# A change to a kernel

A Trainium2 kernel in Tile. Each change is traced through the code before it is run; then its result is given, and at the end why.

## The inputs

From the reference program:

~~~python
D_MODEL = 1024
BATCH = 1
SEQ = 512
DEPTH = 2
N_MIXERS = 2
EPS = 1e-6
HYENA_ORDER = 2
HYENA_EMB_DIM = 33
HYENA_BANDS = (HYENA_EMB_DIM - 1) // 2
HYENA_FILTER_HIDDEN = 64
HYENA_SHORT_CONV = 3
HYENA_FAST_DECAY_PCT = 0.3
HYENA_SLOW_DECAY_PCT = 1.5
HYENA_DECAY_TARGET = 1e-2
HYENA_N_DIRS = 2
MLA_HEADS = 8
QK_NOPE = 128
QK_ROPE = 64
V_HEAD = 128
Q_LORA = 256
KV_LORA = 128
ROPE_THETA = 10000.0
Q_BLOCK = 128
SOFTMAX_SCALE = 1.0 / math.sqrt(QK_NOPE + QK_ROPE)
N_EXPERTS = 16
EXPERT_FF = 1024
EC_CAPACITY_FACTOR = 2
kernel_name = 'hybrid_hyena_mla_ecmoe_encoder'
~~~

The reference program's inputs, by name, type and shape:

~~~text
x: float32 [1, 512, 1024]
c: float32 [1, 1024]
positions: int32 [1, 512]
ada_w: float32 [2, 1024, 6144]
ada_b: float32 [2, 6144]
norm_mix_g: float32 [2, 1024]
norm_ffn_g: float32 [2, 1024]
hy_w_in: float32 [1, 1024, 3072]
hy_b_in: float32 [1, 3072]
hy_conv_w: float32 [1, 3, 3072]
hy_conv_b: float32 [1, 3072]
hy_f_w1: float32 [1, 33, 64]
hy_f_b1: float32 [1, 64]
hy_f_w2: float32 [1, 64, 64]
hy_f_b2: float32 [1, 64]
hy_f_w3: float32 [1, 64, 2048]
hy_f_freq: float32 [1, 64]
hy_f_bias: float32 [1, 1, 1024]
hy_w_out: float32 [1, 1024, 1024]
hy_b_out: float32 [1, 1024]
mla_w_in: float32 [1, 1024, 448]
mla_q_norm_g: float32 [1, 256]
mla_w_qb: float32 [1, 256, 1536]
mla_kv_norm_g: float32 [1, 128]
mla_w_kvb: float32 [1, 128, 2048]
mla_w_out: float32 [1, 1024, 1024]
moe_w_router: float32 [2, 1024, 16]
moe_w_gate: float32 [2, 16, 1024, 1024]
moe_w_up: float32 [2, 16, 1024, 1024]
moe_w_down: float32 [2, 16, 1024, 1024]
final_norm_g: float32 [1024]
~~~

## The kernel

This version passes the check below. Parts that the changes do not touch are left out, as marked.

~~~python
import math
from contextlib import ExitStack
import concourse.bass as bass
import concourse.tile as tile
from concourse import mybir
from concourse.masks import make_identity
FT = mybir.dt.float32
FR = mybir.dt.float32r
BF16 = mybir.dt.bfloat16
I32 = mybir.dt.int32
U32 = mybir.dt.uint32
AF = mybir.ActivationFunctionType
OP = mybir.AluOpType
AX = mybir.AxisListType
P = 128
D = 1024
T = 512
NC = T // P
KD = D // P
HL = 512
EPS = 1e-6
NE = 16
CAP = 64
FF = 1024
HEADS = 8
SM_SCALE = 1.0 / math.sqrt(192.0)
TWO_PI = 2.0 * math.pi
MAGIC = 12582912.0
PI_A = 6.28125
PI_B = TWO_PI - PI_A
def build(tc, ins, out, dbg=None):
    nc = tc.nc
    ctx = ExitStack()
    with ctx:
        _build(ctx, tc, nc, ins, out, dbg)
def _build(ctx, tc, nc, I, out, dbg):
    V, S, G, TE = nc.vector, nc.scalar, nc.gpsimd, nc.tensor
    per = ctx.enter_context(tc.tile_pool(name="per", bufs=1))
    big = ctx.enter_context(tc.tile_pool(name="big", bufs=17))
    med = ctx.enter_context(tc.tile_pool(name="med", bufs=4))
    t2p = ctx.enter_context(tc.tile_pool(name="t2p", bufs=13))
    sm = ctx.enter_context(tc.tile_pool(name="sm", bufs=1))
    psp = ctx.enter_context(tc.tile_pool(name="psp", bufs=8, space=bass.MemoryType.PSUM))
    def slot(shape, name, dt=FT):
        return big.tile(shape, dt, name=name, tag="S")
    def t2(name, shape=None, dt=FT):
        return t2p.tile(shape or [P, HL], dt, name=name, tag="t2")
    def t4(shape, name):
        return med.tile(shape, FT, name=name, tag="t4")
    def bank(name="bk"):
        return psp.tile([P, HL], FT, name=name, tag="bk")
    def tap(name, ap):
        if dbg and name in dbg:
            nc.sync.dma_start(dbg[name], ap)
    def dram(name):
        return I[name]
    TT = V.tensor_tensor
    load = nc.sync.dma_start
    def split(hi, lo, src):
        S.copy(hi, src)
        TT(lo, src, hi.bitcast(FT), op=OP.subtract)
    def mm3(ps, terms):
        n = len(terms)
        for i, (ah, al, bh, bl) in enumerate(terms):
            TE.matmul(ps, ah, bh, start=(i == 0), stop=False)
            TE.matmul(ps, ah, bl, start=False, stop=False)
            TE.matmul(ps, al, bh, start=False, stop=(i == n - 1))
    def dview(name):
        return dram(name)[0].rearrange("(p o) -> p o", o=1)
    zf = t2("zf")
    load(zf[0:33, :], dram("k_zf"))
    wf = sm.tile([64, 3, 64], FT, name="wf")
    load(wf[0:33, 0, :], dram("hy_f_w1")[0])
    fb = sm.tile([P, 3], FT, name="fb")
# ... lines 75 to 94 left out
    def ada_load(l, g, k):
        w_v = dram("ada_w")[l].rearrange("(k p) n -> p k n", p=P)
        w = slot([P, 2048], "ada_w")
        load(w, w_v[:, k, g * 2048:(g + 1) * 2048])
        ada_q.append((l, g, k, w))
    dl = slot([P, D], "dl")
    load(dl, dram("k_delta").rearrange("(o n) -> o n", o=1).to_broadcast([P, D]))
    tq = sm.tile([P, 4], FT, name="tq")
    load(tq, dram("k_tq"))
    ada_load(0, 0, 0)
    fbias = per.tile([P, D], FT, name="fbias", tag="gbc")
    load(fbias[0:1], dram("hy_f_bias")[0])
    x_sb = per.tile([P, NC, D], FT, name="x_sb")
# ... lines 108 to 111 left out
    pos_i = sm.tile([4, P], I32, name="pos_i")
# ... lines 113 to 122 left out
    wrs = per.tile([P, 2, KD, NE], FT, name="wrs")
    ivf = sm.tile([P, 32], FT, name="ivf")
    Cm, Sm, IC, IS = (dft[:, i] for i in range(4))
    def late_loads():
        load(dft[:, 2:4], dram("k_dft")[2:4].rearrange("s r q m -> q s r m"))
        for l in range(2):
            load(wrs[:, l], dram("moe_w_router")[l].rearrange("(k p) e -> p k e", p=P))
        load(ivf, dram("k_invf").rearrange("(o n) -> o n", o=1).to_broadcast([P, 32]))
    ident = per.tile([P, P], FT, name="ident")
    make_identity(nc, ident)
    half = per.tile([P, NC], FT, name="half")
    V.memset(half, -0.5)
    iota1 = per.tile([P, CAP], FT, name="iota1")
    G.iota(iota1, pattern=[[1, CAP]], base=1, channel_multiplier=0, allow_small_or_imprecise_dtypes=True)
    ones = per.tile([P, P], FT, name="ones")
    V.memset(ones, 1.0)
    ones_b = per.tile([P, P], BF16, name="ones_b")
    V.memset(ones_b, 1.0)
    tri0 = t2("tri0", [P, P])
    G.iota(tri0, pattern=[[1, P]], base=0, channel_multiplier=-1, allow_small_or_imprecise_dtypes=True)
    tri_b = per.tile([P, P], BF16, name="tri_b")
    V.tensor_scalar(tri_b, tri0, 0.0, None, op0=OP.is_ge)
    sel16 = per.tile([P, NE], FT, name="sel16")
# ... lines 146 to 148 left out
    cols1 = per.tile([P, 120], FT, name="cols1")
    cols2 = per.tile([P, 43], FT, name="cols2")
    ab = per.tile([P, 96], FT, name="ab")
    pos_c = per.tile([P, NC], FT, name="pos_c")
# ... lines 153 to 157 left out
    gq = cols2[:, 40:42]
    gkv = cols2[:, 42:43]
    csr = per.tile([P, KD, 32], FT, name="csr")
    mods = {}
    def ada_step():
        l, g, k, w = ada_q.pop(0)
        if k == 0:
            ada_acc[l, g] = bank("ada")
        acc = ada_acc[l, g]
        for j in range(4):
            TE.matmul(acc[32 * j:32 * j + 32, :], csr[:, k, :], w[:, j * HL:(j + 1) * HL],
                      start=(k == 0), stop=(k == KD - 1))
        if k == KD - 1:
            row = t2("adarow")
            S.copy(row, acc)
            return lambda: ada_cols(l, g, row)
        return None
    def ada_cols(l, g, row):
        pt = bank("adat")
        for i in range(4):
            TE.transpose(pt[:, i * P:(i + 1) * P], row[:, i * P:(i + 1) * P], ident)
        col = per.tile([P, 4, 4], FT, name=f"mod{l}{g}")
        o = l * 48 + g * 16
        V.tensor_add(col, pt.rearrange("p (i j x) -> p j i x", i=4, x=32)[:, :, :, 0],
                     ab[:, o:o + 16].rearrange("p (j i) -> p j i", i=4))
        mods[l, g] = col.rearrange("p j i -> p (j i)")
    def bcast_cols(col8):
        dst = per.tile([P, D], FT, name="gbc", tag="gbc")
        for h in range(2):
            pb = bank("bc")
            for i in range(4):
                k = h * 4 + i
                dg = sm.tile([P, P], FT, name="dgp", tag="dgp", bufs=2)
                V.tensor_scalar(dg, ident, col8[:, k:k + 1], None, op0=OP.mult)
                TE.matmul(pb[:, i * P:(i + 1) * P], ones, dg, start=True, stop=True)
            S.copy(dst[:, h * HL:(h + 1) * HL], pb)
        return dst
    def scale_cols(col8, g, name):
        a = per.tile([P, KD], FT, name=name)
        V.scalar_tensor_tensor(a, col8, 1.0, g, op0=OP.add, op1=OP.mult)
        return a
    def rstd_of(src, n, width, name, late=False):
        ss = sm.tile([P, n], FT, name=name + "_ss")
        for c in range(n):
            scr = t2("scr").bitcast(BF16)
            S.activation(scr[:, 0:width], src(c), AF.Square, accum_out=ss[:, c:c + 1])
        def fin():
            r = sm.tile([P, n], FT, name=name + "_r")
            V.tensor_scalar(r, ss, 1.0 / width, EPS, op0=OP.mult, op1=OP.add)
            G.tensor_tensor(r, r, half[:, 0:n], op=OP.pow)
            return r
        return fin if late else fin()
    def diags(r, n):
        dg = t2("dg", [P, 4, P])
        for c in range(n):
            V.tensor_scalar(dg[:, c, :], ident, r[:, c:c + 1], None, op0=OP.mult)
        return dg
    def normed(r):
        xh = [slot([P, 2, D], "xh") for _ in range(2)]
        for c in range(NC):
            S.activation(xh[c // 2][:, c % 2, :], x_sb[:, c, :], AF.Copy, scale=r[:, c:c + 1])
        return xh
    def normed_T(xh):
        xT = [slot([P, 4, T], "xhT") for _ in range(2)]
        for k in range(KD):
            pt = bank("hmt")
            for c in range(NC):
                TE.transpose(pt[:, c * P:(c + 1) * P], xh[c // 2][:, c % 2, k * P:(k + 1) * P], ident)
            (V.tensor_copy if k % 2 else S.copy)(xT[k // 4][:, k % 4, :], pt)
        return xT
    def modulated(xT, A, B):
        hi = [slot([P, 4, T], "hmh", FR) for _ in range(2)]
        lo = [slot([P, 4, T], "hml", FR) for _ in range(2)]
        for k in range(KD):
            x_, h_, l_ = (t[k // 4][:, k % 4, :] for t in (xT, hi, lo))
            S.activation(h_, x_, AF.Identity, scale=A[:, k:k + 1], bias=B[:, k:k + 1])
            full = t2("hmf")
            (G if k in (3, 6) else V).tensor_scalar(full, x_, A[:, k:k + 1], B[:, k:k + 1], op0=OP.mult, op1=OP.add)
            if k:
                TT(*prev, op=OP.subtract)
            prev = (l_, full, h_.bitcast(FT))
        TT(*prev, op=OP.subtract)
        return lambda k: (hi[k // 4][:, k % 4, :], lo[k // 4][:, k % 4, :])
    def reduce_angle(dst, a, shift):
# ... lines 242 to 253 left out
    def f_layer(lhsT, rhs, i, n, dst):
        pb = bank("f")
        TE.matmul(pb[0:n, :], lhsT, rhs, start=True, stop=True)
        ang = t2("fang")
        V.tensor_scalar(ang[0:n], pb[0:n, :], fb[0:n, i:i + 1], fb[0:n, 2:3], op0=OP.add, op1=OP.mult)
        red = t2("fred")
        reduce_angle(red[0:n], ang[0:n], 0.0)
        S.activation(dst[0:n], red[0:n], AF.Sin)
    region = ExitStack()
    ET = mybir.EngineType
    region.enter_context(tc.manual_schedule(engines={ET.DVE, ET.Activation, ET.PE, ET.Pool}))
    h1 = t2("fh")
    f_layer(wf[0:33, 0, :], zf[0:33, :], 0, 64, h1)
    w3h = slot([P, 2048], "w3h", FR)
    w3l = slot([P, 2048], "w3l", FR)
    for h in range(2):
        s_ = slice(h * D, (h + 1) * D)
        S.copy(w3h[:, s_], w3r[:, s_])
        G.tensor_tensor(w3l[:, s_], w3r[:, s_], w3h[:, s_].bitcast(FT), op=OP.subtract)
    h2 = t2("fh")
    f_layer(wf[:, 1:3, :].rearrange("p a f -> p (a f)"), h1[0:64, :], 1, P, h2)
    b = bank()
    TE.transpose(b[:, 128:171], v2[0:43, :], ident[0:43, 0:43])
    V.tensor_copy(cols2, b[:, 128:171])
    hs = t2("fhs", None, FR)
    S.copy(hs, h2)
    TT(hs[64:128], h2[64:128], hs[64:128].bitcast(FT), op=OP.subtract)
    hfb = [[slot([P, 4, HL], f"hfb{d}{h}") for h in range(2)] for d in range(2)]
    decs = {}
    def decay(r):
        decs[r] = t4([P, D], "dec")
        S.activation(decs[r], dl, AF.Exp, scale=tq[:, r:r + 1])
    for r in (0, 2, 1, 3):
        decay(r)
    for r in (0, 2, 1, 3):
        for h in range(2):
            sl = slice(h * HL, (h + 1) * HL)
            pair = []
            for d in range(2):
                pb = bank("f3")
                ws_ = slice(d * D + h * HL, d * D + (h + 1) * HL)
                TE.matmul(pb, hs[:, r * P:(r + 1) * P], w3h[:, ws_], start=True, stop=False)
                TE.matmul(pb, hs[:, r * P:(r + 1) * P], w3l[:, ws_], start=False, stop=True)
                dst = t2("fd") if r % 2 == 0 else hfb[d][h][:, r, :]
                V.tensor_mul(dst, pb, decs[r][:, sl])
# ... lines 299 to 302 left out
            if r % 2 == 0:
                G.tensor_tensor(hfb[0][h][:, r, :], pair[0], pair[1], op=OP.add)
                G.tensor_tensor(hfb[1][h][:, r, :], pair[0], pair[1], op=OP.subtract)
        if r == 2:
            x_rstd = rstd_of(lambda c: x_sb[:, c, :], NC, D, "xn", late=True)
            S.activation(csr, cols2[:, 0:8, None].to_broadcast([P, KD, 32]), AF.Silu)
    r0 = x_rstd()
# ... lines 310 to 318 left out
    w1b = per.tile([P, 24], FT, name="w1b")
    edge = per.tile([P, 24, 2], FT, name="edge")
# ... lines 321 to 326 left out
    NQ = 4
    QW = D // NQ
    def butterflies(b01, b23, dst, eng):
        cp = t2("ecp")
        S.copy(cp, b23)
        sm_, df = t2("bsum", [P, 2, 2, P]), t2("bdif", [P, 2, 2, P])
        TT(sm_.rearrange("p a s n -> p (a s n)"), b01, cp, op=OP.add)
        TT(df.rearrange("p a s n -> p (a s n)"), b01, cp, op=OP.subtract)
        TT(dst[:, 0], sm_[:, 0], sm_[:, 1], op=OP.add)
        TT(dst[:, 1], sm_[:, 0], sm_[:, 1], op=OP.subtract)
        bb, d = df[:, 0], df[:, 1]
        eng(dst[:, 2, 0], bb[:, 0], d[:, 1], op=OP.subtract)
        eng(dst[:, 2, 1], bb[:, 1], d[:, 0], op=OP.add)
        eng(dst[:, 3, 0], bb[:, 0], d[:, 1], op=OP.add)
        eng(dst[:, 3, 1], bb[:, 1], d[:, 0], op=OP.subtract)
    Ks = []
    def filter_chunk(ch, late=False):
        h, o = divmod(ch * P, HL)
        sl = slice(o, o + P)
        if ch % 2 == 0:
            Ks.append(slot([P, 2, 4, 2, P], "K"))
        pbs = [bank("ek") for _ in range(2)]
        for r in range(4):
            rb = (4 - r) % 4
            pc_, ps_ = (pbs[r // 2][:, (r % 2) * 256 + j * P:(r % 2) * 256 + (j + 1) * P] for j in range(2))
            if r % 2 == 0:
                TE.matmul(pc_, Cm[:, r, :], hfb[0][h][:, r, sl], start=True, stop=True)
                TE.matmul(ps_, Sm[:, r, :], hfb[1][h][:, r, sl], start=True, stop=True)
            else:
                TE.matmul(pc_, Cm[:, r, :], hfb[0][h][:, r, sl], start=True, stop=False)
                TE.matmul(pc_, Cm[:, rb, :], hfb[1][h][:, rb, sl], start=False, stop=True)
                TE.matmul(ps_, Sm[:, r, :], hfb[0][h][:, r, sl], start=True, stop=False)
                TE.matmul(ps_, Sn[:, rb, :], hfb[1][h][:, rb, sl], start=False, stop=True)
        tail = lambda K=Ks[-1]: butterflies(pbs[0], pbs[1], K[:, ch % 2], G.tensor_tensor)
        if late:
# ... lines 362 to 369 left out
    PRE = 4
    win_v = dram("hy_w_in")[0].rearrange("(k p) n -> p k n", p=P)
    todo = [(0, g, k) for k in range(KD) for g in (1, 2)] + [(1, 0, k) for k in range(KD)]
    def ada_more(n):
        for _ in range(n):
            if todo:
                ada_load(*todo.pop(0))
    def fill(n):
        for _ in range(n):
            if fins:
                fins.pop(0)()
            if ada_q:
                f = ada_step()
                if f:
                    fins.append(f)
    raws = {}
    order = [(2, 0), (1, 0), (0, 0), (2, 1), (1, 1), (0, 1), (2, 2), (1, 2), (2, 3), (1, 3), (0, 2), (0, 3)]
    def fetch_raw(n):
        while len(raws) < min(n, len(order)):
            o, q = order[len(raws)]
            w = slot([P, KD, QW], "win")
            load(w, win_v[:, :, o * D + q * QW:o * D + (q + 1) * QW])
            raws[o, q] = w
    def split_unit(o, q, i):
        ws = slot([P, 2, KD, P], "wsp", FR)
        src = raws[o, q][:, :, i * P:(i + 1) * P]
        S.copy(ws[:, 0], src)
        G.tensor_tensor(ws[:, 1], src, ws[:, 0].bitcast(FT), op=OP.subtract)
        return ws
    def conv_chunk(ws, cc, dst):
        pb = bank("u")
        mm3(pb, [(ws[:, 0, k], ws[:, 1, k], *hm(k)) for k in range(KD)])
        S.activation(dst, pb, AF.Identity, bias=w1b[:, cc:cc + 1], scale=cw[1][:, cc:cc + 1])
        V.scalar_tensor_tensor(dst[:, 1:T], pb[:, 0:T - 1], cw[0][:, cc:cc + 1], dst[:, 1:T], op0=OP.mult, op1=OP.add)
        V.scalar_tensor_tensor(dst[:, 0:T - 1], pb[:, 1:T], cw[2][:, cc:cc + 1], dst[:, 0:T - 1], op0=OP.mult, op1=OP.add)
        V.tensor_add(dst[:, 0:T:T - 1], dst[:, 0:T:T - 1], edge[:, cc, :])
    def z_T(z):
        pz = bank("pz")
        zv = z.rearrange("p (q r) -> p r q", r=4)
        for r in range(4):
            TE.transpose(pz[:, r * P:(r + 1) * P], zv[:, r, :], ident)
        zt = t2("zt", [P, 4, P])
        S.copy(zt.rearrange("p r n -> p (r n)"), pz)
        return zt
    def z_dft(ch, zt):
        eng = TT if ch >= 7 else G.tensor_tensor
        pbs = [bank("ez") for _ in range(2)]
        for r in range(4):
            for j, M in ((0, Cm), (1, Sm)):
                o = (r % 2) * 256 + j * P
                TE.matmul(pbs[r // 2][:, o:o + P], M[:, r, :], zt[:, r, :], start=True, stop=True)
        Pz = t4([P, 4, 2, P], "Pz")
        butterflies(pbs[0], pbs[1], Pz, TT)
        K = Ks[ch // 2][:, ch % 2]
# ... lines 424 to 427 left out
        TT(md, Pz[:, :, 1], K[:, :, 0], op=OP.mult)
        TT(ma, ma, mb, op=OP.subtract)
        TT(mc, mc, md, op=OP.add)
        for s_, y in ((mb, ma), (md, mc)):
            eng(s_[:, 0::2], y[:, 0::2], y[:, 1::2], op=OP.add)
            eng(s_[:, 1::2], y[:, 0::2], y[:, 1::2], op=OP.subtract)
        Gz = Pz
        for j, s_ in ((0, mb), (1, md)):
            eng(Gz[:, 0, j], s_[:, 0], s_[:, 2], op=OP.add)
            eng(Gz[:, 2, j], s_[:, 0], s_[:, 2], op=OP.subtract)
        eng(Gz[:, 1, 0], mb[:, 1], md[:, 3], op=OP.add)
        eng(Gz[:, 1, 1], md[:, 1], mb[:, 3], op=OP.subtract)
        eng(Gz[:, 3, 0], mb[:, 1], md[:, 3], op=OP.subtract)
        eng(Gz[:, 3, 1], md[:, 1], mb[:, 3], op=OP.add)
        return Gz
    yTs = []
    def inverse(ch, Gz, x0):
        if ch % 2 == 0:
            yTs.append(slot([P, 2, 2, T], "yT", FR))
        py = bank("py")
        for r in range(4):
            for g, M in ((0, IC), (1, IS)):
                TE.matmul(py[:, r * P:(r + 1) * P], Gz[:, r, g], M[:, r, :], start=(g == 0), stop=(g == 1))
        xv = x0.rearrange("p (q r) -> p r q", r=4)
        TT(xv, py.rearrange("p (r q) -> p r q", r=4), xv, op=OP.mult)
        split(yTs[ch // 2][:, ch % 2, 0], yTs[ch // 2][:, ch % 2, 1], x0)
    def add_gated(c, h, pb, g1bc):
        sl = slice(h * HL, (h + 1) * HL)
        tm = t2("tm")
        V.tensor_mul(tm, pb, g1bc[:, sl])
        V.tensor_add(x_sb[:, c, sl], x_sb[:, c, sl], tm)
    class OutProj:
        def __init__(self, w_dram, lhs, lo_eng):
            self.w_v = w_dram.rearrange("(k p) n -> p k n", p=P)
            self.raw, self.ws, self.lhs, self.lo = [], [], lhs, lo_eng
            self.pb = {}
        def fetch(self):
            a = len(self.raw)
            w = slot([P, 2, D], "wo")
            load(w, self.w_v[:, 2 * a:2 * a + 2, :])
            self.raw.append(w)
        def split(self):
            w = self.raw[len(self.ws)]
            h, lo = slot([P, 2, D], "woh", FR), slot([P, 2, D], "wol", FR)
            for i in range(2):
                S.copy(h[:, i], w[:, i])
                (TT if i else self.lo)(lo[:, i], w[:, i], h[:, i].bitcast(FT), op=OP.subtract)
            self.ws.append((h, lo))
        def part(self, c, h, a):
            if (c, h) not in self.pb:
                self.pb[c, h] = bank("po")
            pb = self.pb[c, h]
            wh, wl = self.ws[a]
            cs_, hs_ = slice(c * P, (c + 1) * P), slice(h * HL, (h + 1) * HL)
            for i in range(2):
                k = 2 * a + i
                ah, al = (t[:, cs_] for t in self.lhs(k))
                TE.matmul(pb, ah, wh[:, i, hs_], start=(k == 0), stop=False)
                TE.matmul(pb, ah, wl[:, i, hs_], start=False, stop=False)
                TE.matmul(pb, al, wh[:, i, hs_], start=False, stop=(k == KD - 1))
    CH = [(c, h) for c in range(NC) for h in range(2)]
    class WeightStream:
        def __init__(self, l):
            self.items = [(l, n, e, a) for e in range(NE) for n in ("moe_w_gate", "moe_w_up", "moe_w_down") for a in range(4)]
            self.tiles = []
        def fetch(self, n):
            while len(self.tiles) < min(n, len(self.items)):
                l, name, e, a = self.items[len(self.tiles)]
                src = dram(name)[l, e].rearrange("(k p) n -> p k n", p=P)
                if (e, name) == (NE - 1, "moe_w_down"):
                    w = slot([P, 4, HL], "w")
                    k0 = 4 * (a % 2)
                    load(w, src[:, k0:k0 + 4, (a // 2) * HL:(a // 2 + 1) * HL])
                else:
                    w = slot([P, 2, FF], "w")
                    load(w, src[:, 2 * a:2 * a + 2, :])
                self.tiles.append(w)
        def get(self, e, m):
            self.fetch((e * 3 + m + 1) * 4)
            ts = self.tiles[(e * 3 + m) * 4:(e * 3 + m) * 4 + 4]
            if (e, m) == (NE - 1, 2):
                return lambda k, h: ts[2 * h + k // 4][:, k % 4, :]
            return lambda k, h: ts[k // 2][:, k % 2, h * HL:(h + 1) * HL]
    def moe_prep(l, A2, B2):
        wra = t2("wra", [P, KD, 32])
        V.memset(wra, 0.0)
        TT(wra[:, :, 0:NE], wrs[:, l], A2[:, :, None].to_broadcast([P, KD, NE]), op=OP.mult)
        B2r = t4([P, KD, P], "B2r")
        V.tensor_copy(B2r, B2[:, :, None].to_broadcast([P, KD, P]))
        pbz = bank("rb")
        for k in range(KD):
            TE.matmul(pbz[:, 0:NE], B2r[:, k, :], wrs[:, l, k, :], start=(k == 0), stop=(k == KD - 1))
        rb = sm.tile([P, NE], FT, name="rbias")
        V.tensor_copy(rb, pbz[:, 0:NE])
        return wra, rb
    class Router:
        def __init__(self, l, A2, B2):
            self.l, self.A2, self.B2 = l, A2, B2
            self.wra, self.rb = moe_prep(l, A2, B2)
            self.ss = sm.tile([P, NC, 2], FT, name="xss")
            self.r = sm.tile([P, NC], FT, name="xn_r")
            self.lg = sm.tile([P, NC, NE], FT, name="lgt")
            self.cand, self.sorts = None, []
        def half(self, c, h):
            scr = t2("scr").bitcast(BF16)
            S.activation(scr[:, 0:HL], x_sb[:, c, h * HL:(h + 1) * HL], AF.Square, scale=1.0 / 32.0,
                         accum_out=self.ss[:, c, h:h + 1])
        def chunk(self, c):
            ss, r, lg = self.ss, self.r[:, c:c + 1], self.lg[:, c, :]
            if self.cand is None:
                self.cand = t2("cand")
                self.top = self.cand[0:NE, HL - CAP:HL]
            xT = t4([P, KD, P], "x1T")
            for kh in range(2):
                pt = bank("x1t")
                for i in range(4):
                    k = kh * 4 + i
                    TE.transpose(pt[:, i * P:(i + 1) * P], x_sb[:, c, k * P:(k + 1) * P], ident)
                (V.tensor_copy if kh else S.copy)(xT[:, 4 * kh:4 * kh + 4, :], pt.rearrange("p (i q) -> p i q", i=4))
            V.scalar_tensor_tensor(r, ss[:, c, 0:1], EPS, ss[:, c, 1:2], op0=OP.add, op1=OP.add)
            G.tensor_tensor(r, r, half[:, 0:1], op=OP.pow)
            pl = bank("lg")
            for rr in range(2):
                for j in range(4):
                    TE.matmul(pl[32 * j:32 * j + 32, 0:P], self.wra[:, rr * 4 + j, :], xT[:, rr * 4 + j, :],
                              start=(rr == 0), stop=(rr == 1))
            part = t2("lpart", [P, P])
            V.tensor_copy(part, pl[:, 0:P])
            TE.matmul(pl[:, P:P + NE], part, sel16, start=True, stop=True)
            V.scalar_tensor_tensor(lg, pl[:, P:P + NE], r, self.rb, op0=OP.mult, op1=OP.add)
            mx = sm.tile([P, 3], FT, name="lmx", tag="lmx", bufs=2)
            V.tensor_reduce(out=mx[:, 0:1], in_=lg, op=OP.max, axis=AX.X)
# ... lines 560 to 562 left out
            V.tensor_scalar(lg, lg, mx[:, 2:3], None, op0=OP.mult)
            TE.transpose(pl[0:NE, 2 * P:3 * P], lg, ident)
            o = (0, P, 2 * P + CAP, 0)[c]
            n = CAP if c else 0
            cand = self.cand[0:NE, o:o + n + P]
            V.tensor_copy(cand[:, n:], pl[0:NE, 2 * P:3 * P])
            o = (P, 2 * P + CAP, 0, HL - CAP)[c]
            self.sorts.append((self.cand[0:NE, o:o + CAP], cand))
        def sort(self):
            dst, cand = self.sorts.pop(0)
            for i in range(0, CAP, 8):
                V.max(out=dst[:, i:i + 8], in_=cand)
                if i + 8 < CAP:
                    V.match_replace(out=cand, in_to_replace=dst[:, i:i + 8], in_values=cand, imm_value=-1.0)
    def moe(rt, g2, ws, early, on_half, on_chunk):
        A2, B2, r, lg = rt.A2, rt.B2, rt.r, rt.lg
        pf = bank("pf")
        TE.transpose(pf[:, HL - NE:HL], rt.top[:, CAP - 1:CAP].to_broadcast([NE, P]), ident[0:NE, 0:NE])
        thr = pf[:, None, HL - NE:HL].to_broadcast([P, NC, NE])
        m2 = sm.tile([P, 2, NC, NE], BF16, name="m2")
        TT(m2[:, 0], lg, thr, op=OP.is_gt)
        TT(m2[:, 1], lg, thr, op=OP.is_equal)
        pv = pf[:, 0:2 * NC * NE].rearrange("p (s c e) -> p s c e", s=2, c=NC)
        TE.matmul(pv, tri_b, m2, start=True, stop=False)
        for c in range(1, NC):
            TE.matmul(pv[:, :, c:], ones_b, m2[:, :, 0:NC - c], start=False, stop=False)
        for c in range(NC):
            TE.matmul(pv[:, 1], ones_b, m2[:, 0, c:c + 1].to_broadcast([P, NC, NE]), start=False, stop=(c == NC - 1))
        sv2 = sm.tile([P, 2, NC, NE], FT, name="sv2")
# ... lines 592 to 596 left out
        def hots(dst, pr, f):
            for e in range(2):
                for c in range(NC):
                    V.tensor_scalar(dst[:, c, e, :], iota1, sv[:, c, 2 * pr + e:2 * pr + e + 1], f(c, 2 * pr + e),
                                    op0=OP.is_equal, op1=OP.mult)
            return dst
        def gather_hots(pr):
            return hots(t2("ohT", [P, NC, 2, CAP]), pr, lambda c, e: r[:, c:c + 1])
        def gather(q, ohT):
            pg = bank("pg")
            for c in range(NC):
                for kh in range(2):
                    TE.matmul(pg[64 * kh:64 * kh + 64, :], ohT[:, c, q, :], x_sb[:, c, kh * HL:(kh + 1) * HL],
                              start=(c == 0), stop=(c == NC - 1))
            xg = t2("xg")
            S.copy(xg[:, 0:256], pg[:, 0:256])
            V.tensor_copy(xg[:, 256:512], pg[:, 256:512])
            pt = bank("pgt")
            for i in range(4):
                TE.transpose(pt[:, i * P:(i + 1) * P], xg[:, i * P:(i + 1) * P], ident)
            xs = t2("xs", [P, KD, CAP])
            for i in range(4):
                for kh in range(2):
                    k, o = 4 * kh + i, i * P + 64 * kh
                    if kh:
                        V.tensor_scalar(xs[:, k, :], pt[:, o:o + 64], A2[:, k:k + 1], B2[:, k:k + 1], op0=OP.mult, op1=OP.add)
                    else:
                        S.activation(xs[:, k, :], pt[:, o:o + 64], AF.Identity, bias=B2[:, k:k + 1], scale=A2[:, k:k + 1])
            return xs
        def scatter_hots(pr):
            og = t4([P, NC, 4, CAP], "og")
            last = pr + 1 == NE // 2
            hots(og[:, :, 0:4:2] if last else og[:, :, 0:2], pr, lambda c, e: lg[:, c, e:e + 1])
# ... lines 630 to 635 left out
            for o0 in starts:
                po = bank("oh")
                for c in range(NC):
                    TE.transpose(po[:, c * P:(c + 1) * P], og[:, c, o0:o0 + 2].rearrange("p e s -> p (e s)"), ident)
                o = t2("oh")
                S.copy(o, po)
                oh.append(o)
            return oh
# ... lines 644 to 657 left out
        def hid_T(sg):
            ph = bank("ph")
            for i in range(4):
                TE.transpose(ph[:, i * P:(i + 1) * P], sg[:, i * P:(i + 1) * P], ident)
            hT = t2("hT", [P, 4, 2, CAP])
            S.copy(hT.rearrange("p i f c -> p (i f c)"), ph)
            return hT
        def down(e, q, hT, pye):
            wd = ws.get(e, 2)
            alone = e >= NE - 2
            kd = [(k, dh) for k in range(KD) for dh in range(2)]
            if alone:
                kd.sort(key=lambda t: (t[1], t[0]) if e == NE - 1 else (t[0] // 2, t[1], t[0]))
            for k, dh in kd:
                f, i = divmod(k, 4)
                po = 64 * (k % 2 if alone else q ^ dh)
                TE.matmul(pye[dh][po:po + 64, :], hT[:, i, f, :], wd(k, dh),
                          start=(k < 1 + alone), stop=(k > KD - 2 - alone))
        def scatter(pye, oh, last=None):
# ... lines 677 to 685 left out
            def scaled(dh):
                yes[dh] = t2("ye")
                V.tensor_mul(yes[dh], pye[dh], gb[0][:, dh * HL:(dh + 1) * HL])
            scaled(0)
            if not last:
                scaled(1)
            for c, dh in cd:
                if len(yes) < 2 and c == 2:
                    scaled(1)
                pb = bank("sc")
                TE.matmul(pb, oh[dh][:, c * P:(c + 1) * P], yes[dh], start=True, stop=True)
                sl = slice(dh * HL, (dh + 1) * HL)
                V.tensor_add(dst[c // 2][:, c % 2, sl], src[c // 2][:, c % 2, sl], pb)
                if last:
# ... lines 700 to 702 left out
        for pr in range(NE // 2):
# ... lines 704 to 725 left out
            ss = sm.tile([P, NC, 2], FT, name="xs2", tag="xs2", bufs=2)
            def lastc(c, dh):
                scr = t2("scr").bitcast(BF16)
                S.activation(scr[:, 0:HL], x_sb[:, c, dh * HL:(dh + 1) * HL], AF.Square, scale=1.0 / 32.0,
                             accum_out=ss[:, c, dh:dh + 1])
                if not dh:
                    on_half(c)
                else:
                    r = sm.tile([P, 1], FT, name="xr", tag="xr", bufs=4)
                    V.scalar_tensor_tensor(r, ss[:, c, 0:1], EPS, ss[:, c, 1:2], op0=OP.add, op1=OP.add)
                    G.tensor_tensor(r, r, half[:, 0:1], op=OP.pow)
                    on_chunk(c, r)
# ... lines 738 to 747 left out
    while ada_q:
        f = ada_step()
    t_ = filter_chunk(2, late=True)
    f()
    A1 = scale_cols(mods[0, 0][:, 8:16], gmix[0], "A1")
    t3_ = filter_chunk(3, late=True)
    hm = modulated(xT, A1, mods[0, 0][:, 0:8])
    t_()
# ... lines 756 to 761 left out
    def do_T(ch):
        zts[ch] = z_T(cvs.pop(ch))
    def do_dft(ch):
        Gzs[ch] = z_dft(ch, zts.pop(ch))
    def do_inv(ch):
        inverse(ch, Gzs.pop(ch), x0s.pop(ch))
    for ch in range(PRE, KD):
        tasks.append((ch - PRE, filter_chunk, ch))
    raw_pos = {k: i for i, k in enumerate(order)}
    for u, (o, q, i) in enumerate(units):
# ... lines 772 to 795 left out
        if u == 22:
            op0.split()
    op0.split()
    op0.fetch()
    op0.fetch()
# ... lines 801 to 805 left out
    g1bc = bcast_cols(mods[0, 1][:, 0:8])
    bo = t4([P, D], "bo")
    load(bo, dram("hy_b_out").to_broadcast([P, D]))
    A2 = scale_cols(mods[0, 2][:, 0:8], gffn[0], "A2")
# ... lines 810 to 813 left out
    for _, f, ch in tasks[:-1]:
        f(ch)
    op0.split()
    for c, h in CH[:4]:
        op0.part(c, h, 1)
    tasks[-1][1](tasks[-1][2])
    op0.split()
    V.tensor_mul(bo, bo, g1bc)
    for c in range(NC):
# ... lines 823 to 838 left out
    rt.chunk(NC - 1)
    for _ in range(2):
        rt.sort()
    tap("x1", x_sb)
    m10 = mods[1, 0]
    A1b = scale_cols(m10[:, 8:16], gmix[1], "A1b")
    win_s, wqs, xhs = [], [], []
    rots = []
    todo += [(1, g, k) for g in (1, 2) for k in range(KD)]
    def mla_early():
        stream0.fetch(16 * 12)
        raw = []
        for a in range(2):
            w = slot([P, 4, 448], "mwin")
            load(w, dram("mla_w_in")[0].rearrange("(k p) n -> p k n", p=P)[:, 4 * a:4 * a + 4, :])
            raw.append(w)
        ang = t2("ang", [P, NC, 32])
        for c in range(NC):
            V.tensor_scalar(ang[:, c, :], ivf, pos_c[:, c:c + 1], None, op0=OP.mult)
        angf = ang.rearrange("p c f -> p (c f)")
        rot = t2("rot", [P, 2, NC, 32])
        rots.extend((rot[:, 0], rot[:, 1]))
        for dst, sh in ((rot[:, 0], 0.0), (rot[:, 1], math.pi / 2)):
            df = dst.rearrange("p c f -> p (c f)")
            reduce_angle(df, angf, sh)
            S.activation(df, df, AF.Sin)
        raws.update(enumerate(raw))
    def mla_half(c):
        if c < NC - 1:
            return
        for a in range(2):
            w, h, lo = raws[a], slot([P, 4, 448], "mwh", FR), slot([P, 4, 448], "mwl", FR)
            for i in range(0, 4, 2):
                S.copy(h[:, i:i + 2], w[:, i:i + 2])
                (TT if i else G.tensor_tensor)(lo[:, i:i + 2], w[:, i:i + 2], h[:, i:i + 2].bitcast(FT), op=OP.subtract)
            win_s.append((h, lo))
    def mla_chunk(c, r):
        if c % 2 == 0:
            xhs.append(slot([P, 2, D], "xh"))
        xh = xhs[-1][:, c % 2, :]
        S.activation(xh[:, 0:HL], x_sb[:, c, 0:HL], AF.Copy, scale=r)
        V.tensor_scalar(xh[:, HL:], x_sb[:, c, HL:], r, None, op0=OP.mult)
    moe(rt, mods[0, 2][:, 8:16], stream0, mla_early, mla_half, mla_chunk)
    tap("x2", x_sb)
    sn, co = rots
    ada_more(4)
    wkv = slot([P, 2048], "mwkv")
    load(wkv, dram("mla_w_kvb")[0])
    for a in range(2):
        w = slot([P, 1536], "mwq")
        load(w, dram("mla_w_qb")[0][a * P:(a + 1) * P, :])
        wqs.append(w)
    xT = [slot([P, 4, T], "xhT") for _ in range(2)]
    for c in range(NC):
        for kh in range(2):
            pt = bank("hmt")
            for i in range(4):
                k = 4 * kh + i
                TE.transpose(pt[:, i * P:(i + 1) * P], xhs[c // 2][:, c % 2, k * P:(k + 1) * P], ident)
            (V.tensor_copy if kh else S.copy)(xT[kh][:, :, c * P:(c + 1) * P], pt.rearrange("p (i q) -> p i q", i=4))
    fill(2)
    hm = modulated(xT, A1b, m10[:, 0:8])
    fill(1)
    a_sb = slot([P, NC, 448], "a_sb")
    lat = slot([P, 3, T], "lat")
    vt = [slot([P, 2, D], "vt") for _ in range(2)]
    qps = [slot([P, 4, T], "qps", FR) for _ in range(2)]
    wv_v = wkv.rearrange("p (h s x) -> p h s x", h=8, s=2)[:, :, 1, :]
    kr = t2("kr", [P, NC, 2, 2, 32])
    qds, dgs = {}, {}
    def rope(dst, src, n, c):
        cb_ = co[:, c, None, None, :].to_broadcast([P, n, 2, 32])
        sb_ = sn[:, c, None, None, :].to_broadcast([P, n, 2, 32])
        tc_, ts_ = t2("rc", [P, HL // 64, 2, 32]), t2("rs", [P, HL // 64, 2, 32])
        TT(tc_[:, 0:n], src, cb_, op=OP.mult)
        TT(ts_[:, 0:n], src, sb_, op=OP.mult)
        TT(dst[:, :, 0], tc_[:, 0:n, 0], ts_[:, 0:n, 1], op=OP.subtract)
        TT(dst[:, :, 1], tc_[:, 0:n, 1], ts_[:, 0:n, 0], op=OP.add)
    def a_chunk(c):
        pb = bank("a")
        mm3(pb[:, 0:448], [(*(t[:, c * P:(c + 1) * P] for t in hm(k)), *(t[:, k % 4, :] for t in win_s[k // 4])) for k in range(KD)])
        S.copy(a_sb[:, c, :], pb[:, 0:448])
        st = sm.tile([P, 2], FT, name="lst", tag="lst", bufs=2)
        scr = t2("scr").bitcast(BF16)
        S.activation(scr[:, 0:256], a_sb[:, c, 0:256], AF.Square, scale=1.0 / 16.0, accum_out=st[:, 0:1])
        S.activation(scr[:, 0:128], a_sb[:, c, 256:384], AF.Square, scale=1.0 / 16.0, accum_out=st[:, 1:2])
        V.tensor_scalar(st[:, 0:1], st[:, 0:1], EPS, None, op0=OP.add)
        V.tensor_scalar(st[:, 1:2], st[:, 1:2], 2.0, EPS, op0=OP.mult, op1=OP.add)
        G.tensor_tensor(st, st, half[:, 0:2], op=OP.pow)
        dg = t2("dg", [P, 2, P])
        for i in range(2):
            V.tensor_scalar(dg[:, i, :], ident, st[:, i:i + 1], None, op0=OP.mult)
        dgs[c] = dg
        rope(kr[:, c, 0:1], a_sb[:, c, 384:448].rearrange("p (n s f) -> p n s f", n=1, s=2), 1, c)
        V.tensor_copy(kr[:, c, 1], kr[:, c, 0])
    def lat_chunk(c):
        pt = bank("lat")
        for i in range(3):
            TE.matmul(pt[:, i * P:(i + 1) * P], a_sb[:, c, i * P:(i + 1) * P], dgs[c][:, i // 2, :], start=True, stop=True)
        for i in range(3):
            V.tensor_scalar(lat[:, i, c * P:(c + 1) * P], pt[:, i * P:(i + 1) * P], (gq[:, 0:1], gq[:, 1:2], gkv)[i], None, op0=OP.mult)
    def v_chunk(c):
        for h in range(2):
            pb = bank("v")
            TE.matmul(pb.rearrange("p (h x) -> p h x", x=P), lat[:, 2, c * P:(c + 1) * P], wv_v[:, 4 * h:4 * h + 4, :], start=True, stop=True)
            S.copy(vt[c // 2][:, c % 2, h * HL:(h + 1) * HL], pb)
    def qpe_chunk(c):
        pb = bank("qpe")
        for k in range(2):
            pe_v = wqs[k].rearrange("p (h x) -> p h x", x=192)[:, :, 128:192]
            TE.matmul(pb.rearrange("p (h x) -> p h x", x=64), lat[:, k, c * P:(c + 1) * P], pe_v, start=(k == 0), stop=(k == 1))
        qr = t2("qr", [P, 8, 2, 32])
        rope(qr, pb.rearrange("p (n s f) -> p n s f", s=2, f=32), 8, c)
        qd = t4([P, 8, 2, 64], "qd")
        S.copy(qd, qr.rearrange("p n s f -> p n (s f)")[:, :, None, :].to_broadcast([P, 8, 2, 64]))
        qds[c] = qd
    def qpe_T(c):
        for g in range(2):
            pt = bank("qpt")
            for i in range(4):
                TE.transpose(pt[:, i * P:(i + 1) * P], qds[c][:, 4 * g + i].rearrange("p a f -> p (a f)"), ident)
            dst = qps[g][:, :, c * P:(c + 1) * P]
            pv = pt.rearrange("p (i q) -> p i q", i=4)
            S.copy(dst, pv)
            TT(dst[64:128], pv[64:128], dst[64:128].bitcast(FT), op=OP.subtract)
    a_chunk(0)
    ada_more(2)
    fill(1)
    a_chunk(1)
    junk = sm.tile([P, 1], FT, name="junk")
    S.activation(junk, half[:, 0:1], AF.Exp)
    lat_chunk(0)
    a_chunk(2)
    lat_chunk(1)
    v_chunk(0)
    a_chunk(3)
    lat_chunk(2)
    qpe_chunk(0)
    v_chunk(1)
    qpe_chunk(1)
    lat_chunk(3)
    fill(1)
    v_chunk(2)
    qpe_chunk(2)
    v_chunk(3)
    fill(1)
    qpe_chunk(3)
    def head_qk(hd):
        res = []
        pb = bank("qn")
        for k in range(2):
            TE.matmul(pb, wqs[k][:, hd * 192:hd * 192 + 128], lat[:, k, :], start=(k == 0), stop=(k == 1))
        res.append(pb)
        pb = bank("kn")
        TE.matmul(pb, wkv[:, hd * 256:hd * 256 + 128], lat[:, 2, :], start=True, stop=True)
        res.append(pb)
        out_ = []
        for pb in res:
            h, lo = t2("qkh", None, FR), t2("qkl", None, FR)
            split(h, lo, pb)
            out_ += [h, lo]
        return out_
    hqk = {0: head_qk(0)}
    qpe_T(0)
    qpe_T(1)
    pk = bank("kpe")
    for c in range(NC):
        TE.transpose(pk[:, c * P:(c + 1) * P], kr[:, c].rearrange("p n s f -> p (n s f)"), ident)
    kph, kpl = t2("kph", None, FR), t2("kpl", None, FR)
    split(kph, kpl, pk)
    qpe_T(2)
    qpe_T(3)
    fill(1)
    oT = []
    op1 = OutProj(dram("mla_w_out")[0], lambda k: (oT[k // 2][:, k % 2, 0], oT[k // 2][:, k % 2, 1]), G.tensor_tensor)
    stream1 = WeightStream(1)
    pTs = {}
    LOOK = 2
    def scores(i):
        hd, qc = divmod(i, NC)
        qs = slice(qc * P, (qc + 1) * P)
        qh, ql, kh, kl = hqk[hd]
        pb = bank("s")
        qp = qps[hd // 4][:, hd % 4, qs]
        TE.matmul(pb, qh[:, qs], kh, start=True, stop=False)
        TE.matmul(pb, qh[:, qs], kl, start=False, stop=False)
        TE.matmul(pb, ql[:, qs], kh, start=False, stop=False)
        TE.matmul(pb, qp, kph, start=False, stop=False)
        TE.matmul(pb, qp, kpl, start=False, stop=True)
        st = sm.tile([P, 3], FT, name="st", bufs=4)
        V.tensor_reduce(out=st[:, 0:1], in_=pb, op=OP.max, axis=AX.X)
        V.tensor_scalar(st[:, 0:1], st[:, 0:1], -SM_SCALE, None, op0=OP.mult)
        pe = t2("pe")
        S.activation(pe, pb, AF.Exp, scale=SM_SCALE, bias=st[:, 0:1], accum_out=st[:, 1:2])
        V.reciprocal(st[:, 2:3], st[:, 1:2])
        V.tensor_scalar(pe, pe, st[:, 2:3], None, op0=OP.mult)
        return pe
    def probs_T(i, pe):
        hd, qc = divmod(i, NC)
        if qc == 0:
            pTs[hd] = slot([P, NC, T], "pT")
        pt = bank("pt")
        for kc in range(NC):
            TE.transpose(pt[:, kc * P:(kc + 1) * P], pe[:, kc * P:(kc + 1) * P], ident)
        V.tensor_copy(pTs[hd][:, :, qc * P:(qc + 1) * P], pt.rearrange("p (i q) -> p i q", i=4))
    def values(hd):
        po = bank("o")
        for kc in range(NC):
            TE.matmul(po, vt[kc // 2][:, kc % 2, hd * P:(hd + 1) * P], pTs[hd][:, kc, :], start=(kc == 0), stop=(kc == NC - 1))
        if hd % 2 == 0:
            oT.append(slot([P, 2, 2, T], "oT", FR))
        split(oT[-1][:, hd % 2, 0], oT[-1][:, hd % 2, 1], po)
    pes = {}
    n = HEADS * NC
    for i in range(n + LOOK + 1):
        if i < n:
            if i % NC == 2 and i // NC + 1 < HEADS:
                hqk[i // NC + 1] = head_qk(i // NC + 1)
            ada_more(1)
            fill(1)
            pes[i] = scores(i)
        if i in (18, 27, 29):
            op1.fetch()
        if i in (19, 28, 30):
            op1.split()
        if i == 22:
            m11, m12 = mods[1, 1], mods[1, 2]
            A2b = scale_cols(m12[:, 0:8], gffn[1], "A2b")
            B2b = m11[:, 8:16]
            g1bc = bcast_cols(m11[:, 0:8])
            rt = Router(1, A2b, B2b)
        if i >= n:
            op1.part(*CH[i - n], 0)
        j = i - LOOK
        if 0 <= j < n:
            probs_T(j, pes.pop(j))
        j -= 1
        if j >= 0 and j % NC == NC - 1:
            if j == n - 1:
                for c, h in CH[LOOK + 1:4]:
                    op1.part(c, h, 0)
                for c, h in CH[:4]:
                    op1.part(c, h, 1)
            values(j // NC)
    op1.fetch()
    op1.split()
    for c, h in CH[:4]:
        op1.part(c, h, 2)
    for c, h in CH:
        for a in range(3 if (c, h) in CH[:4] else 0, 4):
            op1.part(c, h, a)
            if c > 1 and (h, a) == (0, 0):
                rt.chunk(c - 1)
                rt.sort()
        add_gated(c, h, op1.pb[c, h], g1bc)
        rt.half(c, h)
        if (c, h) == (1, 0):
            rt.chunk(0)
        if c == 1 and h:
            stream1.fetch(12)
    rt.chunk(NC - 1)
    for _ in range(2):
        rt.sort()
    tap("x3", x_sb)
    fgs = []
    o_v = out[0].rearrange("(c p) d -> p c d", p=P)
    def out_early():
        fg = t4([P, D], "fg")
        load(fg[0:1], dram("final_norm_g").rearrange("(o n) -> o n", o=1))
        for h in range(2):
            sl = slice(h * HL, (h + 1) * HL)
            pb = bank("fg")
            TE.matmul(pb, ones[0:1, :], fg[0:1, sl], start=True, stop=True)
            S.copy(fg[:, sl], pb)
        fgs.append(fg)
    def out_half(c):
        if c < 2:
            G.tensor_tensor(x_sb[:, c, 0:HL], x_sb[:, c, 0:HL], fgs[0][:, 0:HL], op=OP.mult)
    def out_chunk(c, r):
        for h in range(2):
            sl = slice(h * HL, (h + 1) * HL)
            if h == 0 and c < 2:
                S.activation(x_sb[:, c, sl], x_sb[:, c, sl], AF.Copy, scale=r)
            else:
                V.scalar_tensor_tensor(x_sb[:, c, sl], x_sb[:, c, sl], r, fgs[0][:, sl], op0=OP.mult, op1=OP.mult)
            load(o_v[:, c, sl], x_sb[:, c, sl])
    moe(rt, m12[:, 8:16], stream1, out_early, out_half, out_chunk)
def shape_constants():
    import numpy as np
    f32 = np.float32
    L = T
    th = math.pi * (2 * np.arange(P) + 1) / 1024.0
    n = 4 * np.arange(P)[None, :] + np.arange(4)[:, None]
    angle = n[:, :, None] * th[None, None, :]
    fwd_c, fwd_s = np.cos(angle), np.sin(angle)
    inv_c = np.swapaxes(fwd_c, 1, 2) / 512.0
    inv_s = np.swapaxes(fwd_s, 1, 2) / 512.0
    k_dft = np.stack([fwd_c, fwd_s, inv_c, inv_s]).astype(f32)
    t = np.linspace(0.0, 1.0, L, dtype=f32)
    w = f32(2.0 * math.pi) * np.arange(L, dtype=f32) / f32(L)
    f = np.linspace(1e-4, 15.0, 16, dtype=f32)
    a = f[None, :] * w[:, None]
    z = np.concatenate([t[:, None], np.cos(a), -np.sin(a)], axis=-1).astype(f32)
    order = n.reshape(-1)
    k_zf = np.ascontiguousarray(z[order].T)
    lo = math.log(1e-2) / 0.3
    hi = math.log(1e-2) / 1.5
    k_delta = np.abs(np.linspace(lo, hi, D, dtype=f32))
    k_tq = np.ascontiguousarray(-t[n].T)
    k_invf = (f32(10000.0) ** (-np.arange(0, 64, 2, dtype=f32) / f32(64))).astype(f32)
    return {"k_dft": k_dft, "k_zf": k_zf, "k_delta": k_delta, "k_tq": k_tq, "k_invf": k_invf}
_INS = ['x', 'c', 'positions', 'ada_w', 'ada_b', 'norm_mix_g', 'norm_ffn_g', 'hy_w_in', 'hy_b_in', 'hy_conv_w',
# ... lines 1151 to 1153 left out
def kernel(**inputs):
# ... lines 1155 to 1161 left out
    for name, a in data.items():
        arrays[f"in_{name}"] = a
        handles[name] = nc.dram_tensor(f"in_{name}", a.shape, mybir.dt.from_np(a.dtype), kind="ExternalInput").ap()
    o = nc.dram_tensor("out_0", (1, T, D), FT, kind="ExternalOutput").ap()
# ... lines 1166 to 1170 left out
~~~

## The check

Each version is built for the chip and then run in the instruction-level simulator with its race detector on. The run must end, and the outputs must be finite and agree with the reference within bounds. A version can fail by a data race, a semaphore race, a deadlock, NaN or inf, wrong values, a read of memory that it has not written, or a refusal by the build. The simulator fills memory that was never written with NaN and refuses most reads of bytes that still belong to an earlier tile. Tile gives a tile its slot at its first write; tiles of one tag take their slots in the order in which the code first writes them, while other ready work may be reordered; a deadlock over slots is found when the kernel is built. The race detector takes semaphore waits and drains, with what follows from them, as order. Queue order serves between TensorE's matmuls and transposes, except in the row-tile case below; on another engine it does not order a compute instruction's write after an earlier compute instruction's read, whatever the distance. It also counts as data races, when nothing orders them, two engines on one PSUM bank and 32-partition quadrant, reads included; two matmuls from different row tiles of one tiling mode into one bank and quadrant; and two Pool instructions in which different Q7 cores both read or both write the same 16 partitions, the cores being counted from each operand's start partition. A wait on an engine's compute instruction covers its earlier compute instructions. Most reads of SBUF or PSUM bytes last written under another tensor's name are refused, padding included.

## Change 1, to the kernel above

~~~diff
--- before.py
+++ after.py
@@ -901,7 +901,7 @@
     fill(1)
     a_sb = slot([P, NC, 448], "a_sb")
     lat = slot([P, 3, T], "lat")
-    vt = [slot([P, 2, D], "vt") for _ in range(2)]
+    lt = slot([P, 2, NC, P], "lt", FR)
     qps = [slot([P, 4, T], "qps", FR) for _ in range(2)]
     wv_v = wkv.rearrange("p (h s x) -> p h s x", h=8, s=2)[:, :, 1, :]
     kr = t2("kr", [P, NC, 2, 2, 32])
@@ -929,6 +929,9 @@
         for i in range(2):
             V.tensor_scalar(dg[:, i, :], ident, st[:, i:i + 1], None, op0=OP.mult)
         dgs[c] = dg
+        ckv = a_sb[:, c, 256:384]
+        S.activation(lt[:, 0, c], ckv, AF.Copy, scale=st[:, 1:2])
+        V.scalar_tensor_tensor(lt[:, 1, c], ckv, st[:, 1:2], lt[:, 0, c].bitcast(FT), op0=OP.mult, op1=OP.subtract)
         rope(kr[:, c, 0:1], a_sb[:, c, 384:448].rearrange("p (n s f) -> p n s f", n=1, s=2), 1, c)
         V.tensor_copy(kr[:, c, 1], kr[:, c, 0])
     def lat_chunk(c):
@@ -937,11 +940,6 @@
             TE.matmul(pt[:, i * P:(i + 1) * P], a_sb[:, c, i * P:(i + 1) * P], dgs[c][:, i // 2, :], start=True, stop=True)
         for i in range(3):
             V.tensor_scalar(lat[:, i, c * P:(c + 1) * P], pt[:, i * P:(i + 1) * P], (gq[:, 0:1], gq[:, 1:2], gkv)[i], None, op0=OP.mult)
-    def v_chunk(c):
-        for h in range(2):
-            pb = bank("v")
-            TE.matmul(pb.rearrange("p (h x) -> p h x", x=P), lat[:, 2, c * P:(c + 1) * P], wv_v[:, 4 * h:4 * h + 4, :], start=True, stop=True)
-            S.copy(vt[c // 2][:, c % 2, h * HL:(h + 1) * HL], pb)
     def qpe_chunk(c):
         pb = bank("qpe")
         for k in range(2):
@@ -970,17 +968,13 @@
     lat_chunk(0)
     a_chunk(2)
     lat_chunk(1)
-    v_chunk(0)
     a_chunk(3)
     lat_chunk(2)
     qpe_chunk(0)
-    v_chunk(1)
     qpe_chunk(1)
     lat_chunk(3)
     fill(1)
-    v_chunk(2)
     qpe_chunk(2)
-    v_chunk(3)
     fill(1)
     qpe_chunk(3)
     def head_qk(hd):
@@ -1036,15 +1030,19 @@
     def probs_T(i, pe):
         hd, qc = divmod(i, NC)
         if qc == 0:
-            pTs[hd] = slot([P, NC, T], "pT")
+            pTs[hd] = [slot([P, NC, T], "pT", FR) for _ in range(2)]
         pt = bank("pt")
         for kc in range(NC):
             TE.transpose(pt[:, kc * P:(kc + 1) * P], pe[:, kc * P:(kc + 1) * P], ident)
-        V.tensor_copy(pTs[hd][:, :, qc * P:(qc + 1) * P], pt.rearrange("p (i q) -> p i q", i=4))
+        split(*(t[:, :, qc * P:(qc + 1) * P] for t in pTs[hd]), pt.rearrange("p (i q) -> p i q", i=4))
     def values(hd):
+        pl = bank("ol")
+        ph, pw = pTs[hd]
+        mm3(pl, [(lt[:, 0, kc], lt[:, 1, kc], ph[:, kc], pw[:, kc]) for kc in range(NC)])
+        ol = t2("ol")
+        S.activation(ol, pl, AF.Copy, scale=gkv)
         po = bank("o")
-        for kc in range(NC):
-            TE.matmul(po, vt[kc // 2][:, kc % 2, hd * P:(hd + 1) * P], pTs[hd][:, kc, :], start=(kc == 0), stop=(kc == NC - 1))
+        TE.matmul(po, wv_v[:, hd], ol, start=True, stop=True)
         if hd % 2 == 0:
             oT.append(slot([P, 2, 2, T], "oT", FR))
         split(oT[-1][:, hd % 2, 0], oT[-1][:, hd % 2, 1], po)
~~~

### Trace

1. Hunks, in order.
 - Hunk 1: `vt` (two `slot` tiles, tag "S") goes; `lt = slot([P, 2, NC, P], "lt", FR)` comes, 1024 words (4 KiB) in an 8 KiB slot.
 - Hunk 2: `a_chunk` writes `lt[:, 0, c]` (ScalarE) and `lt[:, 1, c]` (VectorE) from `a_sb` and `st`.
 - Hunks 3 and 4: `v_chunk` and its four calls go, with banks "v".
 - Hunk 5: `pTs[hd]` becomes two FR slots, filled by `split` from PSUM. `values` takes bank "ol", a new `t2("ol")`, then bank "o", whose matmul reads `wv_v[:, hd]` and `ol`.

2. Is the algebra the same? Before, V was `lat[:, 2]` (ckv times rstd times `gkv`) through `wv_v`, then the sum over keys. Now `pl[latent, q]` is the sum over keys of `lt[key, latent] * pT[key, q]`. The latent index is on partitions, so `scale=gkv`, `cols2[:, 42:43]`, is the right [P, 1] factor. `TE.matmul(po, wv_v[:, hd], ol, ...)` then contracts 128 latents into [128, 512]. For the norm, `st[:, 1:2]` is sum/256 times 2 plus EPS, raised to -0.5 by `G.tensor_tensor(st, st, half[:, 0:2], op=OP.pow)`, which stands before the new lines. The values agree.

3. Are the operands legal? `lt[:, 1, c]` is (ckv * st) - hi, all SBUF operands starting at partition 0, so VectorE has no quadrant mismatch. `split` from `pt` gives VectorE one PSUM input, within the Trainium skill's PSUM limit of one. `mm3` has [128, 128] stationary and [128, 512] moving FR operands written as FR, and its output is one bank. The last matmul is FT on both sides. In `split(*(...), pt...)` the generator yields two items and the third argument is src. Nothing is refused here.

4. Is everything written before it is read? `lt[:, :, c]` is written for c=0..3 by `a_chunk(0..3)`, before `values(0)`. For each head, qc=0..3 covers columns 0..511 of both `pTs` tiles before `values`. `start=(i == 0)` begins the `pl` group and `stop` falls on kc=3. These accesses are complete, and Tile supplies their semaphores.

5. Do the "S" slots (17) suffice around `a_chunk`? `ada_more(4)`, `fill(2)`, `fill(1)` leave one ada weight. Live at `a_chunk(0)`: wkv 1, wqs 2, hm 4, win 4, a_sb 1, lt 1, ada 1 = 14. `ada_more(2)` makes 16, `fill(1)` 15, and `lat` 16. That fits.

6. Do they suffice late in attention, where `wkv` now lives until `values(7)`? At i=30, after `op1.split()`: lt 1, wkv 1, qps[1] 1, oT 3, weights of three units 6, pT of head 6 2 = 14. `probs_T(28)` adds 2 for head 7, giving 16, and `values(6)` opens oT[3], giving 17. The third raw weight has been released by its split. The final `op1.fetch()` and `split()` come after pT of head 7 can go: lt, wkv, oT 4, weights 6, raw 1, new 2 = 15. Tight, yet 17 is enough.

7. The new `ol` shares tag "t2" with `bufs=13`. Is there a slot for it? `values(h)` runs at i = 4h+6, after `head_qk` of the next head in the same trip. Trip i=6: hqk[1] 4, hqk[2] 4, kph and kpl 2, pe(4), pe(5), pe(6) = 13. `probs_T(4)` frees pe(4), giving 12, and `ol` makes 13. It fits exactly. At i=10 the adarow taken at i=9 is released by `fill(1)` before `scores(10)`, so the same 13 holds.

8. Trip i=22 adds a tile. `rt = Router(1, A2b, B2b)` calls `moe_prep`, which takes `wra = t2("wra", [P, KD, 32])`. It is read by `rt.chunk` only after the loop, so it stays live. At this point: hqk[5] 4 (needed by `scores(23)`), hqk[6] 4, kph and kpl 2, pe(20), pe(21), pe(22) = 13. `wra` is the fourteenth and must wait for pe(20).

9. Does that wait already close a cycle, which would contradict the passing kernel? pe(20) is released by the transposes of `probs_T(20)`. Their bank comes after `pbz` in tag order, but `pbz` is written from `B2r` and `wrs`, not from `wra`. So with other ready work passing the waiting memset, `probs_T(20)` completes and `wra` gets pe(20)'s slot. If every engine were still held to program order here, the old kernel would stop at this place; since it passes, the reordering must be available. The end of `region` lies in left-out lines.

10. Now `values(4)` in trip 22. Holders of "t2": hqk[5] 4, hqk[6] 4, kph, kpl 2, pe(21), pe(22), wra = 13. `ol` needs a fourteenth. Which holder can leave?
 - pe(21): `probs_T(21)` needs `bank("pt")`, which is later in tag "bk" than `po = bank("o")` of `values(4)`.
 - pe(22): the same, one trip later.
 - hqk[5]: `scores(23)` first writes `bank("s")`, also after `po`.
 - hqk[6], kph, kpl: later scores, with later banks.
 - wra: `rt.chunk`, later still.

11. Can those banks be written before `po`? Tiles of one tag are first written in code order, so no. The first write of `po` is `TE.matmul(po, wv_v[:, hd], ol, ...)`, which needs `ol`, and `ol` needs a t2 slot. The cycle is closed: `ol` waits for a t2 release, every such release waits for a bank after `po`, and `po` waits for `ol`. Reordering ready work does not break it.

12. Could the old kernel have hit this? Its `values` used no t2 tile, so `po` was written straight from `vt` and `pTs`. At i=23 the old pe(23) also waits as a fourteenth, but its "s" bank is written by matmuls before pe is needed and the next "pt" bank follows, so pe(21) leaves. That agrees with a pass before. Trip 26 would repeat the new cycle: hqk[6], hqk[7] 8, kp 2, wra 1, pe(25), pe(26) = 13, plus `ol`.

13. Remaining places: PSUM has 8 banks and `values` holds two. The ScalarE and VectorE reads of `pt` in `split` are one bank and Tile serialises them. Neither fails earlier.

14. Weighing: the arithmetic, operands, writes and "S" slots hold. The t2 count at i=22 exceeds 13 with no releasable holder ahead of `po`, independent of schedule, and such a cycle is found when the kernel is built. The forecast is a deadlock over slots; the remaining doubt is in the exact lifetime count.

Verdict before the run: it deadlocks (chance of passing: 9 in 100).

### Result

The version deadlocked.

~~~text
DeadlockException: Deadlock detected!
Tile dgp_7347 (needed by I-7348, InstTensorScalarPtr from kernel.py::191) is waiting for a slot of tag 'dgp' (without tag= or offset=, a tile's tag is its name) of pool 'sm' (bufs=2); all of that tag's slots are held by dgp_7341, dgp_7344.
Tile ol_6378 (needed by I-6379, InstActivation from kernel.py::1043) is waiting for a slot of tag 't2' of pool 't2p' (bufs=13); all of that tag's slots are held by kph_5582, kpl_5583, pe_6269, pe_6302, qkh_6163, qkh_6167, qkh_6285, qkh_6289, qkl_6164, qkl_6168, qkl_6286, qkl_6290, wra_6337.
If the tiles on a line above must be live at the same time, raise bufs= for their tag or give some of them another tag.
  line 1164, in kernel: with tile.TileContext(nc) as tc:
~~~

## Trying a fix

Steps 10 and 11 found it: `ol_6378` waits on tag 't2', whose 13 slots hold eight `qkh`/`qkl`, `kph`, `kpl`, two `pe` and `wra_6337`. The 'dgp' line is likely a later `bcast_cols`, stalled behind it. `ol` needs another tag; `t4` has slots free.

~~~diff
--- before.py
+++ after.py
@@ -1040,5 +1040,5 @@
         ph, pw = pTs[hd]
         mm3(pl, [(lt[:, 0, kc], lt[:, 1, kc], ph[:, kc], pw[:, kc]) for kc in range(NC)])
-        ol = t2("ol")
+        ol = t4([P, T], "ol")
         S.activation(ol, pl, AF.Copy, scale=gkv)
         po = bank("o")
~~~

The four `qd` tiles leave tag "t4" at `qpe_T`, before `values(0)`; in trip 22 only `B2r` shares its four slots, and `x1T` comes later. So `ol` gets a slot, `po` is written and the "t2" holders can leave. The shape fits the 1024-word slot, adding no space. The "S" peak of 17 at i=30 is the remaining risk, and recounting finds it fits. Chance of passing: 86 in 100.

The patched version passed the check.

The pass confirms that `ol` as a `t4` tile breaks the cycle and that the remaining slot counts, the "S" peak included, let the build end; the patched version was not run on a chip. The patch cures the fault and keeps the whole change. It gives up one of the four "t4" slots while `ol` lives. The 'dgp' tile is made in `bcast_cols`, whose line 191 the message names; only the later call that issues it lies in left-out lines.

## Why change 1 failed

The deciding rule is in the check text: tiles of one tag are first written in code order, and a deadlock over slots is found when the kernel is built. Since the first write of `po` reads `ol`, a slot for `ol` may not depend on any "bk" bank that comes after `po`. The removed `values` lines took no "t2" tile, which protected the earlier kernel.

On a chip. The build stops while the instructions are being ordered, so no program exists and nothing reaches a chip.

The trace in hindsight. The forecast was right. Steps 8, 10 and 11 decided it. The adarow at i=9 in step 7 and the single ada weight in step 5 hold if the ada queue is empty before `ada_more(4)`, which rests partly on left-out lines. Step 9 inferred reordering from the earlier pass; the message bears it out, since `wra_6337` holds a slot. The pass of the patched version agrees with step 6, whose 17 "S" slots suffice. Step 12 is right that the old kernel gets past i=23, but its reason is wrong: `scores(23)` makes the last reads of hqk[5], so its matmuls free four "t2" slots and pe(23) need not wait for pe(21). The repeat at trip 26 was not reached in the failing build, and in the patched version `ol` takes no "t2" slot there.

To carry over. When the first write of a tile comes to need a new rotating tile, count the new tile's tag at its fullest trip, including long-lived tiles such as `wra`, and check that a slot is free or that some holder can be released without that first write and without the first write of a tile that comes later in either tile's tag.
